# A change to a kernel

A Trainium2 kernel in Tile for eight cores. Each change is traced through the code before it is run; then its result is given, and at the end why.

## The reference

~~~python
import math
import jax, jax.numpy as jnp
from jax import lax
import numpy as np
D_MODEL = 1024
BATCH = 1
SEQ = 512
DEPTH = 1
CHUNK = 64
Q_BLOCK = 128
FOX_HEADS = 8
FOX_HEAD_DIM = 64
FOX_WIDTH = FOX_HEADS * FOX_HEAD_DIM
DIFF_HEADS = 4
DIFF_HALF_DIM = 64
DIFF_HEAD_DIM = 2 * DIFF_HALF_DIM
DIFF_WIDTH = DIFF_HEADS * DIFF_HEAD_DIM
MIX_WIDTH = FOX_WIDTH + DIFF_WIDTH
IN_COLS = 3 * FOX_WIDTH + FOX_HEADS + 3 * DIFF_WIDTH
PEER_HEADS = 8
PEER_N_KEYS = 128
PEER_N_EXPERTS = PEER_N_KEYS * PEER_N_KEYS
PEER_HALF_DIM = 128
PEER_QUERY_DIM = 2 * PEER_HALF_DIM
PEER_TOPK = 16
PEER_TOKEN_BLOCK = 128
RMS_EPS = 1e-6
kernel_name = "hybrid_fox_diffattn_peer_block"
def _rmsnorm(x, g):
    xf = x.astype(jnp.float32)
    y = xf * lax.rsqrt(jnp.mean(xf * xf, axis=-1, keepdims=True) + RMS_EPS)
    return (y * g.astype(jnp.float32)).astype(x.dtype)
def _alibi_slopes(n):
    return jnp.asarray([2.0 ** (-8.0 * (i + 1) / n) for i in range(n)], dtype=jnp.float32)
def _sweep(body, n_blocks):
    out = lax.map(body, jnp.arange(n_blocks))
    nb, b, h, qb, dv = out.shape
    return out.transpose(1, 0, 3, 2, 4).reshape(b, nb * qb, h * dv)
def _forgetting_attention(q, k, v, log_f):
    seq = q.shape[2]
    scale = FOX_HEAD_DIM ** -0.5
    c = jnp.cumsum(log_f, axis=-1)
    key_pos = jnp.arange(seq)
    def body(i):
        start = i * Q_BLOCK
        qb = lax.dynamic_slice_in_dim(q, start, Q_BLOCK, axis=2)
        cq = lax.dynamic_slice_in_dim(c, start, Q_BLOCK, axis=2)
        t = start + jnp.arange(Q_BLOCK)
        logits = (jnp.einsum('bhqd,bhkd->bhqk', qb, k).astype(jnp.float32) * scale
                  + (cq[..., :, None] - c[..., None, :]))
        mask = key_pos[None, :] <= t[:, None]
        p = jax.nn.softmax(jnp.where(mask, logits, -jnp.inf), axis=-1)
        return jnp.einsum('bhqk,bhkd->bhqd', p.astype(v.dtype), v)
    return _sweep(body, seq // Q_BLOCK)
def _differential_attention(q1, k1, q2, k2, v, lam, lambda_init, subln_g):
    seq = q1.shape[2]
    scale = DIFF_HALF_DIM ** -0.5
    slopes = _alibi_slopes(DIFF_HEADS)
    key_pos = jnp.arange(seq)
    def body(i):
        start = i * Q_BLOCK
        q1b = lax.dynamic_slice_in_dim(q1, start, Q_BLOCK, axis=2)
        q2b = lax.dynamic_slice_in_dim(q2, start, Q_BLOCK, axis=2)
        t = start + jnp.arange(Q_BLOCK)
        dist = jnp.abs(t[:, None] - key_pos[None, :]).astype(jnp.float32)
        alibi = -slopes[:, None, None] * dist[None]
        mask = (key_pos[None, :] // CHUNK) <= (t[:, None] // CHUNK)
        l1 = jnp.einsum('bhqd,bhkd->bhqk', q1b, k1).astype(jnp.float32) * scale + alibi
        l2 = jnp.einsum('bhqd,bhkd->bhqk', q2b, k2).astype(jnp.float32) * scale + alibi
        a1 = jax.nn.softmax(jnp.where(mask, l1, -jnp.inf), axis=-1)
        a2 = jax.nn.softmax(jnp.where(mask, l2, -jnp.inf), axis=-1)
        attn = a1 - lam * a2
        o = jnp.einsum('bhqk,bhkd->bhqd', attn.astype(v.dtype), v)
        return _rmsnorm(o, subln_g) * (1.0 - lambda_init)
    return _sweep(body, seq // Q_BLOCK)
def _peer(xn, w_q, sub_keys, u_tab, v_tab):
    b, s, d = xn.shape
    blocks = xn.reshape(-1, PEER_TOKEN_BLOCK, d)
    def body(xb):
        q = (xb @ w_q).reshape(PEER_TOKEN_BLOCK, PEER_HEADS, 2, PEER_HALF_DIM)
        sc = jnp.einsum('thpd,hpkd->thpk', q, sub_keys).astype(jnp.float32)
        s1, i1 = lax.top_k(sc[:, :, 0], PEER_TOPK)
        s2, i2 = lax.top_k(sc[:, :, 1], PEER_TOPK)
        cand = (s1[..., :, None] + s2[..., None, :]).reshape(PEER_TOKEN_BLOCK, PEER_HEADS, -1)
        cidx = (i1[..., :, None] * PEER_N_KEYS + i2[..., None, :]).reshape(PEER_TOKEN_BLOCK, PEER_HEADS, -1)
        top_s, pos = lax.top_k(cand, PEER_TOPK)
        eidx = jnp.take_along_axis(cidx, pos, axis=-1)
        g = jax.nn.softmax(top_s, axis=-1).astype(xb.dtype)
        u_sel = jnp.take(u_tab, eidx, axis=0)
        hid = jax.nn.gelu(jnp.einsum('thkd,td->thk', u_sel, xb), approximate=False) * g
        v_sel = jnp.take(v_tab, eidx, axis=0)
        return jnp.einsum('thk,thkd->td', hid, v_sel)
    return lax.map(body, blocks).reshape(b, s, d)
def setup_float32(seed: int = 0) -> dict:
    key = jax.random.key(0)
    ks = jax.random.split(key, 17)
    f32 = jnp.float32
    n = lambda k, shape, sc: jax.random.normal(k, shape, f32) * sc
    return {
        "x": n(ks[0], (BATCH, SEQ, D_MODEL), 1.0),
        "norm1_g": 1.0 + n(ks[1], (DEPTH, D_MODEL), 0.02),
        "w_in": n(ks[2], (DEPTH, D_MODEL, IN_COLS), D_MODEL ** -0.5),
        "b_f": 2.5 + n(ks[3], (DEPTH, FOX_HEADS), 0.5),
        "lambda_q1": n(ks[4], (DEPTH, DIFF_HALF_DIM), 0.1),
        "lambda_k1": n(ks[5], (DEPTH, DIFF_HALF_DIM), 0.1),
        "lambda_q2": n(ks[6], (DEPTH, DIFF_HALF_DIM), 0.1),
        "lambda_k2": n(ks[7], (DEPTH, DIFF_HALF_DIM), 0.1),
        "subln_g": 1.0 + n(ks[8], (DEPTH, DIFF_HEAD_DIM), 0.02),
        "w_out": n(ks[9], (DEPTH, MIX_WIDTH, D_MODEL), MIX_WIDTH ** -0.5),
        "norm2_g": 1.0 + n(ks[10], (DEPTH, D_MODEL), 0.02),
        "peer_w_q": n(ks[11], (DEPTH, D_MODEL, PEER_HEADS * PEER_QUERY_DIM), D_MODEL ** -0.5),
        "peer_sub_keys": n(ks[12], (DEPTH, PEER_HEADS, 2, PEER_N_KEYS, PEER_HALF_DIM), PEER_HALF_DIM ** -0.5),
        "peer_u": n(ks[13], (DEPTH, PEER_N_EXPERTS, D_MODEL), D_MODEL ** -0.5),
        "peer_v": n(ks[14], (DEPTH, PEER_N_EXPERTS, D_MODEL), 0.5),
        "final_g": 1.0 + n(ks[15], (D_MODEL,), 0.02),
    }
def reference_float32(x, norm1_g, w_in, b_f, lambda_q1, lambda_k1, lambda_q2, lambda_k2,
              subln_g, w_out, norm2_g, peer_w_q, peer_sub_keys, peer_u, peer_v, final_g):
    b, s, _ = x.shape
    split_pts = np.cumsum([FOX_WIDTH, FOX_WIDTH, FOX_WIDTH, FOX_HEADS, DIFF_WIDTH, DIFF_WIDTH])
    h = x
    for layer in range(DEPTH):
        xn = _rmsnorm(h, norm1_g[layer])
        proj = xn @ w_in[layer]
        qa, ka, va, fa, qb, kb, vb = jnp.split(proj, split_pts, axis=-1)
        heads_a = lambda t: t.reshape(b, s, FOX_HEADS, FOX_HEAD_DIM).transpose(0, 2, 1, 3)
        log_f = jax.nn.log_sigmoid((fa + b_f[layer]).astype(jnp.float32)).transpose(0, 2, 1)
        out_a = _forgetting_attention(heads_a(qa), heads_a(ka), heads_a(va), log_f)
        heads_b = lambda t: t.reshape(b, s, DIFF_HEADS, DIFF_HEAD_DIM).transpose(0, 2, 1, 3)
        qb_h, kb_h, vb_h = heads_b(qb), heads_b(kb), heads_b(vb)
        lambda_init = 0.8 - 0.6 * math.exp(-0.3 * layer)
        lam = (jnp.exp(jnp.sum(lambda_q1[layer].astype(jnp.float32) * lambda_k1[layer].astype(jnp.float32)))
               - jnp.exp(jnp.sum(lambda_q2[layer].astype(jnp.float32) * lambda_k2[layer].astype(jnp.float32)))
               + lambda_init)
        out_b = _differential_attention(
            qb_h[..., :DIFF_HALF_DIM], kb_h[..., :DIFF_HALF_DIM],
            qb_h[..., DIFF_HALF_DIM:], kb_h[..., DIFF_HALF_DIM:],
            vb_h, lam, lambda_init, subln_g[layer])
        mixed = jnp.concatenate([out_a, out_b], axis=-1)
        h = h + mixed @ w_out[layer]
        hn = _rmsnorm(h, norm2_g[layer])
        h = h + _peer(hn, peer_w_q[layer], peer_sub_keys[layer], peer_u[layer], peer_v[layer])
    return _rmsnorm(h, final_g)
_drawn_inputs = setup_float32
def setup_float32(seed=0):
    import zlib
    import numpy as np
    out = dict(_drawn_inputs(seed))
    spreads = {}
    factors = {}
    for name, (base, spread) in spreads.items():
        noise = np.random.default_rng([zlib.crc32(name.encode()), seed]).standard_normal(out[name].shape)
        drawn = base * np.exp(spread * noise) if base else spread * noise
        out[name] = __import__('jax').numpy.asarray(drawn.astype(out[name].dtype))
    for name, factor in factors.items():
        out[name] = (out[name] * factor).astype(out[name].dtype)
    return out
def setup_inputs():
    return {k: jnp.asarray(v).astype(jnp.bfloat16) for k, v in setup_float32(0).items()}
def reference(**inputs):
    out = reference_float32(**{k: v.astype(jnp.float32) for k, v in inputs.items()})
    return jax.tree.map(lambda v: v.astype(jnp.bfloat16), out)
~~~

## The kernel

This version passes the check below. Parts that the changes do not touch are left out, as marked.

~~~python
from concourse import mybir
import concourse.bass as bass
import ml_dtypes
from contextlib import ExitStack
import numpy as np
ALU = mybir.AluOpType
AF = mybir.ActivationFunctionType
# ... lines 8 to 13 stand in the diff
ALL = [list(range(8))]
RECTS = ((0, 1, 16), (1, 2, 8), (2, 4, 5), (4, 8, 3), (8, 16, 1))
NCAND = sum((b - a) * n for a, b, n in RECTS)
def input_shard_spec():
    s = ("core_a", "core_b", "hbm")
    return {
# ... lines 20 to 27 left out
def _consts():
    bf = ml_dtypes.bfloat16
    t = np.arange(128)
    tri = np.where(t[None, :] >= t[:, None], -8.0, 0.0).astype(np.float32)
# ... lines 32 to 38 left out
    exp8 = (s[None, :] == np.arange(8)[:, None]).astype(bf)
    dbias = np.zeros((8, 128, 768), np.float32)
    for r in range(8):
        head, par = r // 2, r % 2
        slope = 2.0 ** (-2 * (head + 1))
        for tile, off, n in ((par, 0, 256), (3 - par, 256, 512)):
# ... lines 45 to 47 left out
            dbias[r, :, off:off + n] = np.where(k // 64 <= q // 64, b, NEG)
# ... lines 49 to 52 left out
    cb[0:8, 256:384] = exp8
    return dict(cb=cb, tri=tri, m2=m2, sel=sel.astype(bf), dbias=dbias)
def kernel(tc, ins, outs):
    with tc.manual_schedule():
        _kernel(tc, ins, outs)
def _kernel(tc, ins, outs):
    nc = tc.nc
    V, S, T, P = nc.vector, nc.scalar, nc.tensor, nc.gpsimd
    dram = {k: nc.inline_tensor(v, name="c_" + k) for k, v in _consts().items()}
    X = mybir.AxisListType.X
    stack = ExitStack()
    block = {}
    def open_exchanges(dsts):
        stack.close()
        block["cc"] = stack.enter_context(tc.collective(replica_groups=ALL, shared_outs=dsts, sems=len(dsts)))
        block["n"] = 0
# ... lines 69 to 75 left out
    AG = "R p f -> S p R f"
    with tc.sbuf_pool(name="sb", bufs=1) as sb, tc.psum_pool(name="ps", bufs=1) as ps:
        cnt = [0]
        def bank(tag="a", bufs=4, shape=(128, 512), dt=F32):
            cnt[0] += 1
            return ps.tile(list(shape), dt, name=f"ps{cnt[0]}", tag=tag, bufs=bufs)
        def f2(name, shape=(128, 512), dt=F32):
            cnt[0] += 1
            return sb.tile(list(shape), dt, name=f"{name}_{cnt[0]}", tag="f2", bufs=8)
        def big(name, shape=(128, 8, 512)):
            return sb.tile(list(shape), BF, name=name, tag="t8", bufs=4)
        def small(name, n, dt=F32, bufs=4):
            cnt[0] += 1
            return sb.tile([128, n], dt, name=f"{name}_{cnt[0]}", tag=name, bufs=bufs)
# ... lines 90 to 97 stand in the diff
        for i, k in enumerate(("lambda_q1", "lambda_k1", "lambda_q2", "lambda_k2")):
            nc.sync.dma_start(lamr[:, i, :], ins[k][0:1, :].to_broadcast([128, 64]))
        rows = sb.tile([8, 128], BF, name="rows")
        P.dma_start(rows[:], ins["norm1_g"][0].rearrange("(k p) -> k p", p=128))
        pid = nc.sync.partition_id()
        warm = sb.tile([128, 512], BF, name="warm")
        V.memset(warm[:], 0.0)
        ones = sb.tile([128, 128], BF, name="ones")
        V.memset(ones[:], 1.0)
        def keep_warm(n):
            junk = bank("g", 2)
            for _ in range(n):
                T.matmul(junk[:], lhsT=ones[:], rhs=warm[:], start=True, stop=True)
        keep_warm(5)
        ident, neg, exp8 = cb[:, 0:128], cb[:, 128:256], cb[0:8, 256:384]
        rows2 = sb.tile([2, 128], BF, name="rows2")
        P.dma_start(rows2[0:1, :], ins["norm2_g"][0:1, :])
        P.dma_start(rows2[1:2, :], ins["subln_g"][0:1, :])
        fg8 = sb.tile([8, 128], BF, name="fg8")
        P.dma_start(fg8[:], ins["final_g"].rearrange("(k p) -> k p", p=128))
        W = sb.tile([128, 8, 577], BF, name="W", tag="w9", bufs=2)
        w = ins["w_in"][0]
        tri = sb.tile([128, 128], F32, name="tri")
        dmask = sb.tile([128, 768], F32, name="dmask", tag="eq", bufs=1)
# ... lines 122 to 132 stand in the diff
        skT = sb.tile([128, 256], BF, name="skT")
        nc.sync.dma_start(skT[:], ins["peer_sub_keys"][0, 0].rearrange("a k c -> (a k) c"), transpose=True)
        UT = [sb.tile([128, 8, 512], BF, name=f"UT{r}", tag="uv", bufs=5) for r in range(4)]
        def load_u(r):
            nc.sync.dma_start(UT[r][:], ins["peer_u"][0][r * 512:(r + 1) * 512, :], transpose=True)
        load_u(0)
# ... lines 139 to 141 left out
        def load_wq():
            V.memset(wod[:, :, 0:1], 0.0)
            V.memset(wq[:, :, 0:1], 0.0)
            nc.sync.dma_start(wod[:], ins["w_out"][0][512:1024, :].rearrange("(h p) c -> p h c", p=128))
            nc.sync.dma_start(wq[:], ins["peer_w_q"][0].rearrange("(k p) c -> p k c", p=128))
        sel = sb.tile([128, 8, 128], BF, name="sel")
        m2 = sb.tile([128, 128], F32, name="m2")
        Vt = [sb.tile([128, 4, 1024], BF, name=f"Vt{r}", tag="uv", bufs=5) for r in range(4)]
        def load_v(r):
            for j in range(4):
                i = r * 4 + j
                nc.sync.dma_start(Vt[r][:, j, :], ins["peer_v"][0][i * 128:(i + 1) * 128, :])
# ... lines 154 to 156 left out
        onef = sb.tile([128, 128], F32, name="onef")
        V.memset(onef[:], 1.0)
        vv = sb.tile([128, 4, 256], BF, name="vv")
        V.memset(vv[:, :, 0:64], 1.0)
        epst = sb.tile([128, 1], F32, name="epst")
        V.memset(epst[:], EPS)
        pv = V.partition_id()
        def rstd_of(out, src, scale):
            S.activation(out, src, AF.Ln, bias=epst[0:out.shape[0], :], scale=scale)
# ... lines 166 to 172 stand in the diff
        rbp = bank("s", 2)
        rb = f2("rb")
        xg = big("xg")
        def gain(k):
            V.tensor_scalar(xg[:, k, :], xT[:, k, :], gcol[:, k:k + 1], None, ALU.mult)
        def square(k, eng):
            if eng is S:
                S.activation(sq[:, k, :], xT[:, k, :], AF.Square)
            else:
                eng.tensor_tensor(sq[:, k, :], xT[:, k, :], xT[:, k, :], ALU.mult)
# ... lines 183 to 186 left out
        for k in range(8):
            if k < 4:
                square(k, S)
            elif k < 6:
                square(k, V)
        iotj = sb.tile([128, 128, 16], BF, name="iotj")
        P.iota(iotj[:], [[1, 128], [0, 16]], base=0, channel_multiplier=0, allow_small_or_imprecise_dtypes=True)
# ... lines 194 to 224 stand in the diff
        zf = sb.tile([128, 4], F32, name="zf")
        V.tensor_copy(rc[:], rcp[:, 0:4])
        V.tensor_tensor(zf[:], pf[:, 0:4], rc[:], ALU.mult)
        V.tensor_scalar(zf[:], zf[:], bfc[:, 0:1], None, ALU.add)
        az = sb.tile([128, 4], F32, name="az")
        V.scalar_tensor_tensor(az[:], zf[:], -1.0, zf[:], ALU.mult, ALU.max)
# ... lines 231 to 251 stand in the diff
        V.tensor_tensor(kd[:], pdk[:], rb[:], ALU.mult)
        qd = sb.tile([128, 2, 128], BF, name="qd")
        sl0 = (pv % 2) * 128
# ... lines 255 to 330 stand in the diff
            ops[h] = op, oz
        def fox_norm(h):
# ... lines 333 to 359 stand in the diff
        hnT = big("hnT")
        rs2 = sb.tile([128, 4], F32, name="rs2")
        rc2 = sb.tile([128, 4], F32, name="rc2")
        qhi = sb.tile([128, 2, 2, 256], BF, name="qhi")
        qlo = sb.tile([128, 2, 2, 256], BF, name="qlo")
        def project(h):
            hl = slice(h * 256, (h + 1) * 256)
            hp = [bank(), bank()]
            for r in range(8):
                for t in range(2):
                    T.matmul(hp[t][:, 0:128], lhsT=wof[t * 64:(t + 1) * 64, r, :], rhs=exg[h][t * 64:(t + 1) * 64, r, 0:128],
                             start=(r == 0), stop=False)
            for t in range(2):
                for r in range(8):
                    if (r % 2 if h == 0 else 1 - r % 2) == t:
                        T.matmul(hp[t][:, 0:128], lhsT=wod[:, r // 2, :], rhs=exg[h][:, r, 128:256], start=False, stop=(r >= 6))
                tl = slice(h * 256 + t * 128, h * 256 + (t + 1) * 128)
                V.tensor_tensor(hs[:, tl], hp[t][:, 0:128], xT[:, bass.ds(pv, 1), tl].rearrange("p a f -> p (a f)"), ALU.add)
            V.tensor_scalar(hgx[h][:, 0:256], hs[:, hl], gcol[:, 8:9], None, ALU.mult)
            hsq = sb.tile([128, 256], BF, name=f"hsq{h}")
            S.activation(hsq[:], hs[:, hl], AF.Square)
            sp2 = bank("g", 2)
            for t in range(2):
                T.matmul(sp2[:, t:t + 1], lhsT=hsq[:, t * 128:(t + 1) * 128], rhs=ones[:, 0:1], start=True, stop=True)
            V.tensor_copy(hgx[h][:, 256:258], sp2[:, 0:2])
            V.tensor_tensor(hgx[h][:, 258:260], sp2[:, 0:2], hgx[h][:, 256:258], ALU.subtract)
            exchange(hgT[:, h], hgx[h][:], AG)
        rbps, qps = {}, {}
        def renorm_a(h):
            cl = slice(2 * h, 2 * h + 2)
            V.tensor_reduce(rs2[:, cl], hgT[:, h, :, 256:260].rearrange("p r (a c) -> p c r a", a=2), mybir.AxisListType.XY, ALU.add)
            rstd_of(rs2[:, cl], rs2[:, cl], 1.0 / 1024)
            dgs = f2("dgs", (128, 2, 128))
            for t in range(2):
                V.tensor_scalar(dgs[:, t, :], identf[:], rs2[:, 2 * h + t:2 * h + t + 1], None, ALU.mult)
            rbps[h] = dgs
        def queries(h):
            hl = slice(h * 256, (h + 1) * 256)
            dgs = rbps[h]
            rbp2 = bank("g", 2)
            qps[h] = qp = bank("a", 4, (128, 2, 256))
            for p in range(2):
                for k in range(8):
                    T.matmul(qp[:, p, :], lhsT=wq[:, k, p * 128:(p + 1) * 128], rhs=hgT[:, h, k, 0:256], start=(k == 0), stop=(k == 7))
                if p == 0:
                    for t in range(2):
                        T.matmul(rbp2[:, t * 128:(t + 1) * 128], lhsT=onef[:], rhs=dgs[:, t, :], start=True, stop=True)
            hn = sb.tile([128, 256], BF, name=f"hn{h}")
            V.scalar_tensor_tensor(hn[:], hs[:, hl], gcol[:, 8:9], rbp2[:, 0:256], ALU.mult, ALU.mult)
            exchange(hnT[:, :, hl], hn[:], AG)
# ... lines 410 to 452 stand in the diff
        project(1)
        renorm_a(0)
        queries(0)
        renorm_a(1)
        queries_out(0)
        queries(1)
        V.tensor_scalar(rc2[:], rs2[:], 0.5, None, ALU.mult)
# ... lines 460 to 464 left out
        def scores(pair):
            sc = bank("s", 2, (128, 2, 2, 128))
            scs.append(sc)
            for h in range(2):
                sl = slice(h * 128, (h + 1) * 128)
                for p in range(2):
                    T.matmul(sc[:, h, p, :], lhsT=qhi[:, pair, p, sl], rhs=skT[:, p * 128:(p + 1) * 128], start=True, stop=False)
                    T.matmul(sc[:, h, p, :], lhsT=qlo[:, pair, p, sl], rhs=skT[:, p * 128:(p + 1) * 128], start=False, stop=True)
        S.preload_act_table_set("gelu_and_others")
        st_ = [dict() for _ in range(4)]
        def route_a(qq):
            d = st_[qq]
            sc = scs[qq // 2][:, qq % 2]
            m = sb.tile([128, 2, 16], F32, name=f"m{qq}", tag="m", bufs=2)
            ix = sb.tile([128, 2, 16], U32, name=f"ix{qq}", tag="ix", bufs=2)
            tmp = sb.tile([128, 2, 128], F32, name=f"tm{qq}", tag="tm", bufs=2)
            for p in range(2):
                V.max(m[:, p, 0:8], sc[:, p, :])
            for p in range(2):
                V.match_replace(tmp[:, p, :], m[:, p, 0:8], sc[:, p, :], -BIG)
# ... lines 485 to 490 left out
            ca = small("ca", NCAND, bufs=2)
            ce = small("ce", NCAND, bufs=2)
            cd = sb.tile([128, 2, 16], F32, name=f"cd{qq}", tag="cd", bufs=2)
            def rects(eng, dst, src):
                o = 0
                for a, b, n in RECTS:
                    eng.tensor_tensor(dst[:, o:o + (b - a) * n].rearrange("p (a n) -> p a n", n=n),
                                      src[:, 0, a:b].unsqueeze(2).to_broadcast([128, b - a, n]),
                                      src[:, 1, 0:n].unsqueeze(1).to_broadcast([128, b - a, n]), ALU.add)
                    o += (b - a) * n
            rects(V, ca, m)
            V.tensor_scalar(cd[:, 0, :], ix[:, 0, :], 128.0, None, ALU.mult)
            V.tensor_copy(cd[:, 1, :], ix[:, 1, :])
            rects(P, ce, cd)
            tv = small("tv", 16, bufs=2)
            ti = small("ti", 16, U32, 2)
            ca2 = small("ca2", NCAND, bufs=2)
            V.max(tv[:, 0:8], ca[:])
            V.match_replace(ca2[:], tv[:, 0:8], ca[:], -BIG)
            V.max_index(ti[:, 0:8], tv[:, 0:8], ca[:])
            V.max(tv[:, 8:16], ca2[:])
            dd = sb.tile([128, 4, 16], F32, name=f"d{qq}", tag="d", bufs=2)
            V.max_index(ti[:, 8:16], tv[:, 8:16], ca2[:])
            V.tensor_scalar(dd[:, 0, :], tv[:], tv[:, 0:1], None, ALU.subtract)
            S.activation(dd[:, 1, :], dd[:, 0, :], AF.Tanh, scale=rc2[:, qq:qq + 1])
            tf = small("tf", 16, BF, 2)
            V.tensor_copy(tf[:], ti[:])
            eq = sb.tile([128, NCAND, 16], BF, name=f"eq{qq}", tag="eqb", bufs=1)
            V.tensor_tensor(eq[:], iotc[:], tf[:].unsqueeze(1).to_broadcast([128, NCAND, 16]), ALU.is_equal)
            ep = sb.tile([128, NCAND, 16], F32, name=f"ep{qq}", tag="eq", bufs=1)
            P.tensor_tensor(ep[:], eq[:], ce[:].unsqueeze(2).to_broadcast([128, NCAND, 16]), ALU.mult)
            z = small("z", 2, bufs=2)
            pk = sb.tile([128, 3, 16], BF, name=f"pk{qq}", tag="pk", bufs=2)
            V.tensor_scalar(dd[:, 2, :], dd[:, 1, :], -1.0, 1.0, ALU.mult, ALU.add)
            V.reciprocal(dd[:, 2, :], dd[:, 2, :])
            V.scalar_tensor_tensor(dd[:, 3, :], dd[:, 1, :], 1.0, dd[:, 2, :], ALU.add, ALU.mult, accum_out=z[:, 0:1])
            V.reciprocal(z[:, 1:2], z[:, 0:1])
            V.tensor_scalar(pk[:, 2, :], dd[:, 3, :], z[:, 1:2], None, ALU.mult)
# ... lines 529 to 538 left out
        def send_routes(qq):
            tp = bank("g", 2, (128, 4, 128), BF)
# ... lines 541 to 544 left out
            exchange(own[:].rearrange("p a b -> p (a b)"), pkT[:], "R (w k) (S u) -> S (R k) (w u)", True, sizes=dict(u=16, k=16))
            st_[qq]["own"] = own
        def onehots(qq):
            own = st_[qq]["own"]
            def bc(i):
                return own[:, i, :].unsqueeze(1).to_broadcast([128, 128, 16])
            AB = sb.tile([128, 2, 128, 16], BF, name=f"AB{qq}", tag="w9", bufs=2)
# ... lines 552 to 554 left out
            V.tensor_tensor(A, A, bc(2), ALU.mult)
            st_[qq]["AB"] = (A, B)
        def gates(qq, cs):
            A, B = st_[qq]["AB"]
            if 0 in cs:
                st_[qq]["Gs"] = sb.tile([128, 128, 16], BF, name=f"Gs{qq}", tag="Gs", bufs=2)
            Gs = st_[qq]["Gs"]
            for c in cs:
                gp = bank("g", 2, (128, 4, 128))
                for u in range(4):
                    T.matmul(gp[:, u, :], lhsT=B[:, :, c * 4 + u], rhs=A[:, :, c * 4 + u], start=True, stop=True)
                S.activation(Gs[:, :, c * 4:(c + 1) * 4], gp[:].rearrange("p u i -> p i u"), AF.Copy)
            if 3 in cs:
                Gr = Grs[qq]
                exchange(Gr[:], Gs[:].rearrange("p (c i) u -> p c (i u)", c=8), "R p S f -> S p R f", True)
                st_[qq]["Gr"] = Gr
        hid = [big("hid0"), big("hid1")]
        def hidden(i):
            hh = bank()
            for k in range(8):
                T.matmul(hh[:], lhsT=UT[i // 4][:, k, (i % 4) * 128:(i % 4 + 1) * 128], rhs=hnT[:, k, :], start=(k == 0), stop=(k == 7))
            S.activation(hid[i // 8][:, i % 8, :], hh[:], AF.Gelu)
        def gate_hidden(qq, z):
            gv = st_[qq]["Gr"][:].rearrange("p R (i u) -> p i R u", u=16)
            hv = hid[z][:, :, qq * 128:(qq + 1) * 128].rearrange("p i (R u) -> p i R u", R=8)
            V.tensor_tensor(hv, hv, gv[:, z * 8:(z + 1) * 8], ALU.mult)
        def residual():
            htp = bank()
            for qq in range(4):
                T.transpose(htp[:, qq * 128:(qq + 1) * 128], hs[:, qq * 128:(qq + 1) * 128], identf[:])
            hts = f2("hts")
            S.activation(hts[:], htp[:], AF.Copy)
            exchange(hown[:].rearrange("p a b -> p (a b)"), hts[:], "R (S u) f -> S (R u) f", True, sizes=dict(u=16))
        def outputs(qq, half):
            sl = slice(qq * 128, (qq + 1) * 128)
            hl = slice(half * 512, (half + 1) * 512)
            if half == 0:
                st_[qq]["os"] = f2("os", (128, 1024), BF)
                st_[qq]["rv"] = rvs[qq]
            osb, rv = st_[qq]["os"], st_[qq]["rv"]
            ov = bank()
            for i in range(16):
                T.matmul(ov[:], lhsT=hid[i // 8][:, i % 8, sl], rhs=Vt[i // 4][:, i % 4, hl], start=(i == 0), stop=(i == 15))
            S.activation(osb[:, hl], ov[:], AF.Copy)
            if qq == 3:
                exchange(rv[:, hl], osb[:, hl], "R (S u) d -> S (R u) d", True, sizes=dict(u=16))
            elif half == 1:
                exchange(rv[:], osb[:], "R (S u) d -> S (R u) d", True, sizes=dict(u=16))
        def finish_a(qq):
            rv = st_[qq]["rv"]
            pr = bank("s", 2)
            for s in range(8):
                T.matmul(pr[:, 0:128], lhsT=sel[:, s, :], rhs=rv[:, s * 128:(s + 1) * 128], start=(s == 0), stop=(s == 7))
            h2 = small("h2", 128, bufs=2)
            V.tensor_tensor(h2[:], pr[:, 0:128], hown[:, qq, :], ALU.add)
            s2 = small("s2", 2, bufs=2)
            jk = small("jk", 128, bufs=2)
            S.activation(jk[:], h2[:], AF.Square, accum_out=s2[:, 0:1])
            st_[qq].update(h2=h2, s2=s2)
        def finish_b(qq):
            sl = slice(qq * 128, (qq + 1) * 128)
            h2, s2 = st_[qq]["h2"], st_[qq]["s2"]
            pm = bank("s", 2)
            T.matmul(pm[:, 0:1], lhsT=m2[:], rhs=s2[:, 0:1], start=True, stop=True)
            rstd_of(s2[:, 1:2], pm[:, 0:1], 1.0)
            y = small("y", 128, BF, 2)
            V.scalar_tensor_tensor(y[:], h2[:], s2[:, 1:2], fgs[:], ALU.mult, ALU.mult)
            yg = ygs[qq]
            exchange(yg[:], y[:], "R (s u) d -> S (R u) (s d)", sizes=dict(u=16))
# ... lines 624 to 643 stand in the diff
                if i in (3, 7, 11):
                    load_v(i // 4 + 1)
# ... lines 646 to 651 stand in the diff
        route_b(1)
        onehots(0)
        hid_range(8, 9)
        send_routes(1)
        gates(0, (0, 1))
        hid_range(9, 10)
# ... lines 658 to 671 left out
        S.preload_act_table_set("natural_log_exp_and_others")
# ... lines 673 to 703 left out
~~~

## The check

Each version is built for the chip and then run in the instruction-level simulator with its race detector on. The run must end, and the outputs must be finite and agree with the reference within bounds. A version can fail by a data race, a semaphore race, a deadlock, NaN or inf, wrong values, a read of memory that it has not written, or a refusal by the build. The simulator fills memory that was never written with NaN and refuses most reads of bytes that still belong to an earlier tile. Tile gives a tile its slot at its first write; tiles of one tag take their slots in the order in which the code first writes them, while other ready work may be reordered; a deadlock over slots is found when the kernel is built.

## Change 1, to the kernel above

~~~diff
--- before.py
+++ after.py
@@ -8,6 +8,7 @@
 BF = mybir.dt.bfloat16
 F32 = mybir.dt.float32
 U32 = mybir.dt.uint32
+F16 = mybir.dt.float16
 EPS = 1e-6
 BIG = 3e38
 NEG = -1e30
@@ -90,8 +91,8 @@
         xT = big("xT")
         cb = sb.tile([128, 384], BF, name="cb")
         S.dma_start(cb[:], dram["cb"][:, :])
+        S.dma_start(xT[:], ins["x"][0], transpose=True)
         S.preload_act_table_set("natural_log_exp_and_others")
-        S.dma_start(xT[:], ins["x"][0], transpose=True)
         bfc = sb.tile([128, 1], BF, name="bfc")
         nc.sync.dma_start(bfc[:], ins["b_f"][0:1, :].to_broadcast([128, 1]))
         lamr = sb.tile([128, 4, 64], BF, name="lamr")
@@ -122,11 +123,10 @@
         def load_w(*parts):
             for o, src, n in parts:
                 nc.sync.dma_start(W[:, :, o:o + n], w[:, bass.ds(src, n)].rearrange("(k p) c -> p k c", p=128))
-        load_w((0, pid * 64, 64), (64, pid * 64 + 512, 64), (576, pid + 1536, 1))
+        load_w((576, pid + 1536, 1), (0, pid * 64, 64), (64, pid * 64 + 512, 64), (256, (pid // 2) * 128 + 2056, 128))
         nc.sync.dma_start(tri[:], dram["tri"][:, :])
-        load_w((256, (pid // 2) * 128 + 2056, 128), (128, (pid // 2) * 128 + 1544, 128), (384, pid * 64 + 1024, 64))
+        load_w((128, (pid // 2) * 128 + 1544, 128), (384, pid * 64 + 1024, 64), (448, (pid // 2) * 128 + 2568, 128))
         nc.sync.dma_start(dmask[:], dram["dbias"][bass.ds(pid, 1)].rearrange("a p f -> (a p) f"))
-        load_w((448, (pid // 2) * 128 + 2568, 128))
         wof = sb.tile([128, 8, 128], BF, name="wof")
         for t in range(2):
             nc.sync.dma_start(wof[t * 64:(t + 1) * 64], ins["w_out"][0][0:512, :].rearrange("(h p) c -> p h c", p=64))
@@ -166,7 +166,7 @@
             S.activation(out, out, AF.Exp, scale=-0.5)
         pt = bank("s", 2)
         T.matmul(pt[:, 0:8], lhsT=rows[:], rhs=ident[0:8, 0:8], start=True, stop=True)
-        keep_warm(9)
+        keep_warm(13)
         gcol = sb.tile([128, 10], F32, name="gcol")
         V.tensor_copy(gcol[:, 0:8], pt[:, 0:8])
         sq = big("sq")
@@ -194,31 +194,40 @@
         iotc = sb.tile([128, NCAND, 16], BF, name="iotc")
         P.iota(iotc[:], [[1, NCAND], [0, 16]], base=0, channel_multiplier=0, allow_small_or_imprecise_dtypes=True)
         pqk = bank()
+        pf = bank("g", 2)
+        T.matmul(pf[:, 0:4], lhsT=ones[:], rhs=warm[:, 0:4], start=True, stop=False, skip_group_check=True)
+        def forget(ks):
+            for k in ks:
+                for tt in range(4):
+                    T.matmul(pf[:, tt:tt + 1], lhsT=xg[:, k, tt * 128:(tt + 1) * 128], rhs=W[:, k, 576:577], start=False,
+                             stop=(k == 7), skip_group_check=True)
         def qk(ks):
             for k in ks:
                 T.matmul(pqk[:], lhsT=W[:, k, 0:128], rhs=xg[:, k, :], start=(k == 0), stop=(k == 7))
         def sums(ks):
             for k in ks:
-                T.matmul(rbp[:], lhsT=ones[:], rhs=sq[:, k, :], start=(k == 0), stop=(k == 7))
-        sums((0, 1))
-        qk(range(5))
-        sums((2, 6, 4, 3, 5, 7))
-        qk(range(5, 8))
-        pf = bank("g", 2)
-        for tt in range(4):
-            for k in range(8):
-                T.matmul(pf[:, tt:tt + 1], lhsT=xg[:, k, tt * 128:(tt + 1) * 128], rhs=W[:, k, 576:577], start=(k == 0), stop=(k == 7))
+                T.matmul(rbp[:], lhsT=ones[:], rhs=sq[:, k, :], start=(k == 0), stop=(k == 4))
+        forget((0, 1))
+        sums((0,))
+        forget((2, 3))
+        sums((1,))
+        forget((4, 5))
+        sums((6, 2))
+        forget((6, 7))
+        qk(range(3))
+        sums((3, 7, 5, 4))
+        qk(range(3, 8))
         rstd_of(rb[:], rbp[:], 1.0 / 1024)
         identf = sb.tile([128, 128], F32, name="identf")
-        def project_in(o):
-            p = bank()
-            for k in range(8):
+        def project_in(p, o, ks=range(8)):
+            for k in ks:
                 T.matmul(p[:], lhsT=W[:, k, o:o + 128], rhs=xg[:, k, :], start=(k == 0), stop=(k == 7))
-            return p
+        pdk, pdq = bank(), bank()
+        project_in(pdk, 256, (0, 1, 2))
         rcp = bank("g", 2)
         for t in range(4):
             T.matmul(rcp[:, t:t + 1], lhsT=rb[0:1, t * 128:(t + 1) * 128], rhs=onef[0:1, 0:1], start=True, stop=True)
-        pdk = project_in(256)
+        project_in(pdk, 256, range(3, 8))
         qT = sb.tile([64, 512], BF, name="qT")
         kT = sb.tile([64, 512], BF, name="kT")
         rc = sb.tile([128, 4], F32, name="rc")
@@ -231,21 +240,21 @@
         S.activation(az[:], az[:], AF.Exp, scale=-1.0)
         S.activation(az[:], az[:], AF.Ln, bias=1.0)
         V.tensor_tensor(qT[:], pqk[0:64, :], rb[0:64, :], ALU.mult)
-        lf = sb.tile([128, 7], F32, name="lf")
+        lf = sb.tile([128, 8], F32, name="lf")
         V.scalar_tensor_tensor(lf[:, 0:4], zf[:], 0.0, az[:], ALU.min, ALU.subtract)
-        V.tensor_scalar(lf[:, 4:5], lf[:, 0:1], -8.0, None, ALU.mult)
+        V.tensor_scalar(lf[:, 5:6], lf[:, 0:1], -8.0, None, ALU.mult)
         for i in (1, 2):
-            V.scalar_tensor_tensor(lf[:, 4 + i:5 + i], lf[:, i:i + 1], -8.0, lf[:, 3 + i:4 + i], ALU.mult, ALU.add)
+            V.scalar_tensor_tensor(lf[:, 5 + i:6 + i], lf[:, i:i + 1], -8.0, lf[:, 4 + i:5 + i], ALU.mult, ALU.add)
+        scratch = sb.tile([128, 2304], F32, name="scratch", tag="w9", bufs=2)
+        gate, cpr = scratch[:, 0:512], scratch[:, 512:1024]
+        for tt in range(4):
+            V.tensor_scalar(cpr[:, tt * 128:(tt + 1) * 128], tri[:], lf[:, tt:tt + 1], lf[:, 4 + tt:5 + tt] if tt else 0.0, ALU.mult, ALU.add)
         V.tensor_tensor(kT[:], pqk[64:128, :], rb[64:128, :], ALU.mult)
+        project_in(pdq, 128, (0, 1, 2, 3))
         cp = bank("s", 2)
-        for tt in range(4):
-            sl = slice(tt * 128, (tt + 1) * 128)
-            T.matmul(cp[:, sl], lhsT=lf[:, tt:tt + 1].to_broadcast([128, 128]), rhs=tri[:], start=True, stop=(tt == 0))
-            if tt:
-                T.matmul(cp[:, sl], lhsT=lf[:, 3 + tt:4 + tt].to_broadcast([128, 128]), rhs=onef[:], start=False, stop=True)
-        gate = f2("gate")
-        S.activation(gate[:], cp[:], AF.Copy)
-        pdq = project_in(128)
+        T.matmul(cp[:], lhsT=onef[:], rhs=cpr, start=True, stop=True)
+        project_in(pdq, 128, (4, 5, 6, 7))
+        S.activation(gate, cp[:], AF.Copy)
         pt2 = bank("g", 2)
         T.matmul(pt2[:, 0:2], lhsT=rows2[:], rhs=ident[0:2, 0:2], start=True, stop=True)
         kd = sb.tile([128, 512], BF, name="kd")
@@ -255,76 +264,89 @@
         sl1 = 384 - (pv % 2) * 128
         V.tensor_tensor(qd[:, 0, :], pdq[:, bass.ds(sl0, 128)], rb[:, bass.ds(sl0, 128)], ALU.mult)
         V.tensor_tensor(qd[:, 1, :], pdq[:, bass.ds(sl1, 128)], rb[:, bass.ds(sl1, 128)], ALU.mult)
-        def late_vectors():
+        sgcol = sb.tile([128, 1], F32, name="sgcol")
+        lamt = sb.tile([128, 1], F32, name="lamt")
+        lam = lamt[:, 0:1]
+        lj = scratch[:, 1024:1152].rearrange("p (a b) -> p a b", a=2)
+        l2 = sb.tile([128, 2], F32, name="l2")
+        def late_a():
             V.tensor_copy(gcol[:, 8:10], pt2[:, 0:2])
             V.tensor_scalar(sgcol[:], gcol[:, 9:10], 1.0 - 0.2, None, ALU.mult)
             for i in range(2):
                 V.tensor_tensor(lj[:, i, :], lamr[:, 2 * i, :], lamr[:, 2 * i + 1, :], ALU.mult)
-            V.tensor_reduce(l2[:], lj[:], X, ALU.add)
+            V.tensor_reduce(l2[:], lj, X, ALU.add)
             S.activation(l2[:], l2[:], AF.Exp)
-        sgcol = sb.tile([128, 1], F32, name="sgcol")
-        lamt = sb.tile([128, 1], F32, name="lamt")
-        lam = lamt[:, 0:1]
-        lj = sb.tile([128, 2, 64], F32, name="lj")
-        l2 = sb.tile([128, 2], F32, name="l2")
-        def values(tt, tag, bufs):
-            pvf = bank(tag, bufs)
+        def late_b():
+            V.scalar_tensor_tensor(lam, l2[:, 1:2], -(0.8 - 0.6), l2[:, 0:1], ALU.add, ALU.subtract)
+        ident16 = sb.tile([128, 128], F16, name="ident16")
+        V.tensor_copy(ident16[:], ident)
+        nb2 = {"a": 4, "s": 2, "g": 2}
+        fsp, fes, dsp, dps, dfs, dgs_, tps, pvs = {}, {}, {}, {}, {}, {}, {}, {}
+        pT0 = sb.tile([128, 3, 128], BF, name="pT0", tag="Gs", bufs=2)
+        pT1 = sb.tile([128, 4, 2, 128], BF, name="pT1", tag="Gs", bufs=2)
+        def val(tt, tag):
+            pvs[tt] = bank(tag, nb2[tag])
             for k in range(8):
-                T.matmul(pvf[:, 0:192], lhsT=xg[:, k, tt * 128:(tt + 1) * 128], rhs=W[:, k, 384:576], start=(k == 0), stop=(k == 7))
-            S.activation(vv[:, tt, 64:256], pvf[:, 0:192], AF.Copy, scale=rc[:, tt:tt + 1])
-        pT = sb.tile([128, 4, 512], BF, name="pT", tag="Gs", bufs=2)
-        fsp, fes, dsp, dfs = {}, {}, {}, {}
-        def fox_scores(tt, tag="a"):
+                T.matmul(pvs[tt][:, 0:192], lhsT=xg[:, k, tt * 128:(tt + 1) * 128], rhs=W[:, k, 384:576], start=(k == 0), stop=(k == 7))
+        def val_out(tt):
+            S.activation(vv[:, tt, 64:256], pvs[tt][:, 0:192], AF.Copy, scale=rc[:, tt:tt + 1])
+        def fox_scores(tt, tag):
             n = (tt + 1) * 128
-            fsp[tt] = sp = bank(tag, 4 if tag == "a" else 2)
+            fsp[tt] = sp = bank(tag, nb2[tag])
             T.matmul(sp[:, 0:n], lhsT=qT[:, tt * 128:n], rhs=kT[:, 0:n], start=True, stop=False, skip_group_check=True)
             T.matmul(sp[:, tt * 128:n], lhsT=ident, rhs=neg, start=False, stop=True, skip_group_check=True)
         def diff_scores(s_, n, tag):
             for c in range(2):
-                dsp[s_, c] = bank(tag, 4 if tag == "a" else 2)
+                dsp[s_, c] = bank(tag, nb2[tag])
                 T.matmul(dsp[s_, c][:, 0:n], lhsT=qd[c * 64:(c + 1) * 64, s_, :], rhs=kd[c * 64:(c + 1) * 64, 0:n], start=True, stop=True)
-        def fox_exp(tt):
+        def fox_max(tt):
             n = (tt + 1) * 128
             e = f2(f"ef{tt}")
             st = small("st", 4, bufs=8)
             V.tensor_tensor_reduce(out=e[:, 0:n], in0=fsp[tt][:, 0:n], in1=gate[:, 0:n], scale=-0.125, scalar=BIG, op0=ALU.add, op1=ALU.min,
                                    accum_out=st[:, 0:1])
+            fes[tt] = e, st
+        def fox_exp(tt):
+            n = (tt + 1) * 128
+            e, st = fes[tt]
             fes[tt] = pb = small("pb", 512, BF, 4)
             S.activation(pb[:, 0:n], e[:, 0:n], AF.Exp, scale=-1.0, bias=st[:, 0:1])
-        def diff_exp(s_, n, off, cs=(0, 1)):
-            for c in cs:
-                e = f2(f"ed{s_}{c}")
-                st = small("st", 4, bufs=8)
-                V.tensor_tensor_reduce(out=e[:, 0:n], in0=dsp[s_, c][:, 0:n], in1=dmask[:, off:off + n], scale=-0.125, scalar=BIG,
-                                       op0=ALU.add, op1=ALU.min, accum_out=st[:, 0:1])
-                S.activation(e[:, 0:n], e[:, 0:n], AF.Exp, scale=-1.0, bias=st[:, 0:1], accum_out=st[:, 1:2])
-                dfs[s_, c] = e, st
-        def fox_transpose(tt):
-            tp = bank("a", 4, (128, 4, 128), BF)
+        def diff_max(s_, c, n, off):
+            e = f2(f"ed{s_}{c}")
+            st = small("st", 4, bufs=8)
+            V.tensor_tensor_reduce(out=e[:, 0:n], in0=dsp[s_, c][:, 0:n], in1=dmask[:, off:off + n], scale=-0.125, scalar=BIG,
+                                   op0=ALU.add, op1=ALU.min, accum_out=st[:, 0:1])
+            dfs[s_, c] = e, st
+        def diff_exp(s_, c, n):
+            e, st = dfs[s_, c]
+            dps[s_, c] = p = f2(f"pd{s_}{c}", (128, 512), F16)
+            S.activation(p[:, 0:n], e[:, 0:n], AF.Exp, scale=-1.0, bias=st[:, 0:1], accum_out=st[:, 1:2])
+        def diff_scale(s_):
+            for c in range(2):
+                st = dfs[s_, c][1]
+                V.reciprocal(st[:, 2:3], st[:, 1:2])
+                dgs_[s_, c] = d = small("dg16", 128, F16, 4)
+                if c:
+                    V.tensor_tensor(st[:, 2:3], st[:, 2:3], lam, ALU.mult)
+                V.tensor_scalar(d[:], ident16[:], st[:, 2:3], None, ALU.mult)
+        def fox_transpose(tt, tp, o):
             for kb in range(tt + 1):
-                T.transpose(tp[:, kb, :], fes[tt][:, kb * 128:(kb + 1) * 128], ident)
-            V.tensor_copy(pT[:, 0:tt + 1, tt * 128:(tt + 1) * 128], tp[:, 0:tt + 1, :])
-        def diff_weights(s, n):
-            (e1, s1), (e2, s2) = dfs[s, 0], dfs[s, 1]
-            if s == 0:
-                V.scalar_tensor_tensor(lam, l2[:, 0:1], 0.8 - 0.6, l2[:, 1:2], ALU.add, ALU.subtract)
-            V.reciprocal(s1[:, 2:3], s1[:, 1:2])
-            V.reciprocal(s2[:, 2:3], s2[:, 1:2])
-            V.tensor_tensor(s2[:, 3:4], s2[:, 2:3], lam, ALU.mult)
-            V.tensor_scalar(e2[:, 0:n], e2[:, 0:n], s2[:, 3:4], None, ALU.mult)
-            pb = small("pb", 512, BF, 4)
-            V.scalar_tensor_tensor(pb[:, 0:n], e1[:, 0:n], s1[:, 2:3], e2[:, 0:n], ALU.mult, ALU.subtract)
-            return pb
+                T.transpose(tp[:, o + kb, :], fes[tt][:, kb * 128:(kb + 1) * 128], ident)
         exs = [sb.tile([128, 256], BF, name=f"exs{h}") for h in range(2)]
         exg = [sb.tile([128, 8, 256], BF, name=f"exg{h}", tag="Gr", bufs=4) for h in range(2)]
-        ops = {}
-        def fox_av(h):
-            ops[h] = op = bank()
-            last = 2 * h + 1
-            for kb in range(last + 1):
-                lo = max(kb, 2 * h) * 128
-                T.matmul(op[:, lo - h * 256:256], lhsT=vv[:, kb, 0:128], rhs=pT[:, kb, lo:h * 256 + 256], start=(kb == 0),
-                         stop=(kb == last), skip_group_check=True)
+        ops, pds, ods, rsds, osqs = {}, {}, {}, {}, {}
+        def fox_av(h, tag):
+            ops[h] = op = bank(tag, nb2[tag])
+            if h == 0:
+                T.matmul(op[:, 0:256], lhsT=vv[:, 0, 0:128], rhs=pT0[:, 0:2, :], start=True, stop=False, skip_group_check=True)
+                T.matmul(op[:, 128:256], lhsT=vv[:, 1, 0:128], rhs=pT0[:, 2, :], start=False, stop=True, skip_group_check=True)
+            else:
+                for kb in range(4):
+                    lo = 0 if kb < 3 else 1
+                    T.matmul(op[:, lo * 128:256], lhsT=vv[:, kb, 0:128], rhs=pT1[:, kb, lo:2, :], start=(kb == 0), stop=(kb == 3),
+                             skip_group_check=True)
+        def fox_inv(h):
+            op = ops[h]
             oz = sb.tile([128, 256], F32, name=f"oz{h}", tag="oz", bufs=1)
             S.activation(oz[64:128, 0:256], op[0:64, 0:256], AF.Ln)
             S.activation(oz[64:128, 0:256], oz[64:128, 0:256], AF.Exp, scale=-1.0)
@@ -333,27 +355,30 @@
             op, oz = ops[h]
             for t in range(2):
                 V.tensor_tensor(exs[h][t * 64:(t + 1) * 64, 0:128], op[64:128, t * 128:(t + 1) * 128], oz[64:128, t * 128:(t + 1) * 128], ALU.mult)
-        pds, ods, rsds = {}, {}, {}
-        def diff_transpose(s, n, pb, copy):
+        def diff_transpose(s_, n, tag):
+            tps[s_] = tp = bank(tag, nb2[tag], (128, 4, 128))
+            for kb in range(n // 128):
+                for c in range(2):
+                    T.matmul(tp[:, kb, :], lhsT=dps[s_, c][:, kb * 128:(kb + 1) * 128], rhs=dgs_[s_, c][:], start=(c == 0), stop=(c == 1))
+        def diff_out(s_, n):
             nb = n // 128
-            tp = bank("g", 2, (128, 4, 128), BF)
+            pds[s_] = pd = sb.tile([128, 4, 128], BF, name=f"pd{s_}", tag="pd", bufs=2)
+            V.tensor_copy(pd[:, 0:nb, :], tps[s_][:, 0:nb, :])
+        def diff_av(s_, n, tag):
+            nb = n // 128
+            ods[s_] = od = bank(tag, nb2[tag])
             for kb in range(nb):
-                T.transpose(tp[:, kb, :], pb[:, kb * 128:(kb + 1) * 128], ident)
-            pds[s] = pd = sb.tile([128, 4, 128], BF, name=f"pd{s}", tag="pd", bufs=2)
-            copy(pd[:, 0:nb, :], tp[:, 0:nb, :])
-        def diff_av(s, n):
-            nb = n // 128
-            ods[s] = od = bank()
-            for kb in range(nb):
-                T.matmul(od[:, 0:128], lhsT=vv[:, kb, 128:256], rhs=pds[s][:, kb, :], start=(kb == 0), stop=(kb == nb - 1))
-            osq = sb.tile([128, 128], BF, name=f"osq{s}")
-            S.activation(osq[:], od[:, 0:128], AF.Square)
-            ssp = bank("g", 2)
+                T.matmul(od[:, 0:128], lhsT=vv[:, kb, 128:256], rhs=pds[s_][:, kb, :], start=(kb == 0), stop=(kb == nb - 1))
+        def diff_square(s_, tag):
+            osq = sb.tile([128, 128], BF, name=f"osq{s_}")
+            S.activation(osq[:], ods[s_][:, 0:128], AF.Square)
+            osqs[s_] = ssp = bank(tag, nb2[tag])
             T.matmul(ssp[:, 0:128], lhsT=ones[:], rhs=osq[:], start=True, stop=True)
-            rsds[s] = rsd = sb.tile([128, 128], F32, name=f"rsd{s}")
-            rstd_of(rsd[:], ssp[:, 0:128], 1.0 / 128)
-        def diff_norm(s):
-            V.scalar_tensor_tensor(exs[s][:, 128:256], ods[s][:, 0:128], sgcol[:, 0:1], rsds[s][:], ALU.mult, ALU.mult)
+        def diff_rstd(s_):
+            rsds[s_] = rsd = sb.tile([128, 128], F32, name=f"rsd{s_}")
+            rstd_of(rsd[:], osqs[s_][:, 0:128], 1.0 / 128)
+        def diff_norm(s_):
+            V.scalar_tensor_tensor(exs[s_][:, 128:256], ods[s_][:, 0:128], sgcol[:, 0:1], rsds[s_][:], ALU.mult, ALU.mult)
         hs = f2("hs")
         hgx = [sb.tile([128, 260], BF, name=f"hgx{h}") for h in range(2)]
         hgT = big("hgT", (128, 2, 8, 260))
@@ -410,43 +435,71 @@
         def queries_out(h):
             S.activation(qhi[:, h], qps[h][:], AF.Copy)
             V.tensor_tensor(qlo[:, h], qps[h][:], qhi[:, h], ALU.subtract)
-        fox_scores(0)
+        fox_scores(0, "a")
         diff_scores(0, 256, "g")
-        fox_scores(1)
+        fox_scores(1, "a")
+        fox_max(0)
         fox_exp(0)
-        diff_exp(0, 256, 0)
+        diff_max(0, 0, 256, 0)
+        diff_exp(0, 0, 256)
+        diff_max(0, 1, 256, 0)
+        diff_exp(0, 1, 256)
+        fox_max(1)
         fox_exp(1)
-        values(0, "s", 2)
-        late_vectors()
-        values(1, "s", 2)
+        val(0, "s")
+        val(1, "s")
         diff_scores(1, 512, "a")
-        fox_transpose(0)
-        w0 = diff_weights(0, 256)
-        fox_transpose(1)
-        diff_exp(1, 512, 256, (0,))
-        diff_transpose(0, 256, w0, V.tensor_copy)
-        fox_av(0)
-        diff_exp(1, 512, 256, (1,))
-        fox_scores(2)
-        fox_scores(3)
-        diff_av(0, 256)
+        late_a()
+        val_out(0)
+        val_out(1)
+        diff_max(1, 0, 512, 256)
+        late_b()
+        diff_scale(0)
+        diff_exp(1, 0, 512)
+        tp0 = bank("a", 4, (128, 4, 128), BF)
+        fox_transpose(0, tp0, 0)
+        fox_transpose(1, tp0, 1)
+        V.tensor_copy(pT0[:], tp0[:, 0:3, :])
+        diff_transpose(0, 256, "a")
+        diff_out(0, 256)
+        diff_max(1, 1, 512, 256)
+        fox_av(0, "g")
+        diff_av(0, 256, "g")
+        fox_inv(0)
+        diff_square(0, "s")
+        fox_scores(2, "a")
+        fox_scores(3, "a")
         fox_norm(0)
-        fox_exp(2)
+        diff_rstd(0)
+        fox_max(2)
         diff_norm(0)
         open_exchanges([exg[0][:], exg[1][:], hgT[:, 0], hgT[:, 1], hnT[:, :, 0:256], hnT[:, :, 256:512]])
         exchange(exg[0][:], exs[0][:], AG)
         load_wq()
-        values(2, "a", 4)
-        values(3, "a", 4)
+        diff_exp(1, 1, 512)
+        fox_exp(2)
+        fox_max(3)
+        diff_scale(1)
         fox_exp(3)
-        w1 = diff_weights(1, 512)
-        fox_transpose(2)
-        diff_transpose(1, 512, w1, lambda o, i: S.activation(o, i, AF.Copy))
-        fox_transpose(3)
-        diff_av(1, 512)
-        fox_av(1)
+        val(2, "s")
+        val(3, "s")
+        val_out(2)
+        val_out(3)
+        diff_transpose(1, 512, "a")
+        tp2 = bank("a", 4, (128, 4, 128), BF)
+        fox_transpose(2, tp2, 0)
+        tp3 = bank("a", 4, (128, 4, 128), BF)
+        fox_transpose(3, tp3, 0)
+        diff_out(1, 512)
+        V.tensor_copy(pT1[:, 0:3, 0, :], tp2[:, 0:3, :])
+        V.tensor_copy(pT1[:, :, 1, :], tp3[:])
+        diff_av(1, 512, "g")
+        diff_square(1, "s")
+        fox_av(1, "g")
+        diff_rstd(1)
+        fox_inv(1)
+        diff_norm(1)
         fox_norm(1)
-        diff_norm(1)
         exchange(exg[1][:], exs[1][:], AG)
         V.tensor_copy(identf[:], ident)
         project(0)
@@ -624,20 +677,16 @@
             nc.sync.dma_start(outs[0][0][sl, :], yg[:])
         scores(0)
         scores(1)
+        fgp = bank("g", 2)
+        T.matmul(fgp[:, 0:128], lhsT=exp8, rhs=fg8[:], start=True, stop=True)
+        fgs = sb.tile([128, 128], F32, name="fgs")
+        S.activation(fgs[:], fgp[:, 0:128], AF.Copy)
         hown = sb.tile([128, 4, 128], F32, name="hown")
         owns = [sb.tile([128, 3, 16], BF, name=f"own{q}") for q in range(4)]
         Grs = [sb.tile([128, 8, 256], BF, name=f"Gr{q}", tag="Gr", bufs=4) for q in range(4)]
         rvs = [sb.tile([128, 1024], BF, name=f"rv{q}") for q in range(4)]
         ygs = [sb.tile([128, 1024], BF, name=f"yg{q}") for q in range(4)]
         flat = "p a b -> p (a b)"
-        open_exchanges([hown[:].rearrange(flat), owns[0][:].rearrange(flat), owns[1][:].rearrange(flat), Grs[0][:],
-                        owns[2][:].rearrange(flat), Grs[1][:], owns[3][:].rearrange(flat), rvs[0][:], Grs[2][:], rvs[1][:], Grs[3][:],
-                        ygs[0][:], rvs[2][:], ygs[1][:], rvs[3][:, 0:512], ygs[2][:], rvs[3][:, 512:1024], ygs[3][:]])
-        fgp = bank("g", 2)
-        T.matmul(fgp[:, 0:128], lhsT=exp8, rhs=fg8[:], start=True, stop=True)
-        fgs = sb.tile([128, 128], F32, name="fgs")
-        S.activation(fgs[:], fgp[:, 0:128], AF.Copy)
-        residual()
         def hid_range(a, b):
             for i in range(a, b):
                 hidden(i)
@@ -646,6 +695,10 @@
         route_a(0)
         hid_range(0, 5)
         route_b(0)
+        open_exchanges([hown[:].rearrange(flat), owns[0][:].rearrange(flat), owns[1][:].rearrange(flat), Grs[0][:],
+                        owns[2][:].rearrange(flat), Grs[1][:], owns[3][:].rearrange(flat), rvs[0][:], Grs[2][:], rvs[1][:], Grs[3][:],
+                        ygs[0][:], rvs[2][:], ygs[1][:], rvs[3][:, 0:512], ygs[2][:], rvs[3][:, 512:1024], ygs[3][:]])
+        residual()
         send_routes(0)
         route_a(1)
         hid_range(5, 8)
~~~

### Trace

1. Hunks in diff order.
- Adds `F16`; moves the ACT table preload behind the `xT` DMA.
- `load_w`: the same W column ranges, reordered.
- `keep_warm(13)`.
- `pf` (tag g) gets a zero-start matmul; `forget`/`qk`/`sums` interleave; `rbp` stops at k==4.
- `project_in` takes a bank; `pdk`, `pdq` are tag a.
- `lf` has 8 columns; `scratch` (tag w9) holds `gate`, `cpr`, `lj`; `cp` becomes one fp32 matmul.
- `late_a`/`late_b` with lam negated; `ident16`, `dg16`, f16 `pd` tiles (tag f2); `pT0`, `pT1` (tag Gs).
- Attention is split into max, exp, transpose, av and norm, with new order and bank tags.
- The second `open_exchanges` and `residual()` move after `route_b(0)`; `fgp` moves up.

2. W coverage. The ranges are 576:577, 0:64, 64:128, 256:384, then 128:256, 384:448, 448:576. Together they are 0:577 with no gap. `forget` reads column 576, `qk` 0:128, `project_in` 256:384 and 128:256, `val` 384:576. Every read has a load issued before it in code, and Tile makes the semaphores.

3. `pf` accumulation. `T.matmul(pf[:, 0:4], lhsT=ones[:], rhs=warm[:, 0:4], start=True` writes zeros, since `V.memset(warm[:], 0.0)`. Could a later start clear the bits of another column? All 32 forget matmuls have `start=False`. The Trainium skill's PSUM page says a matmul without first_mm adds where the bit is set; the zero matmul set the bits for columns 0..3 in all four quadrants. Each column gets k = 0..7 from `forget((0,1))`, `(2,3)`, `(4,5)`, `(6,7)`. The sums are right.

4. `rbp`. The order is 0, 1, 6, 2, 3, 7, 5, 4: eight distinct k, start at 0 first, stop at 4 last. `pqk` gets `range(3)`, then 3..7. `pdk` gets 0..2, then 3..7; `pdq` 0..3, then 4..7. Other groups interleaved with them are in other banks.

5. Gate arithmetic. `lf[:,5] = -8*lf0`. At i=1, `lf[:,6] = -8*lf1 + lf5`; at i=2, `lf[:,7] = -8*lf2 + lf6`. cpr block tt is `tri*lf[tt] + lf[4+tt]`: tt=1 takes column 5, tt=3 takes column 7, and tt=0 takes the immediate 0.0. Column 4 is never written: is it read? The conditional `if tt else 0.0` avoids it. Summing over partitions through `onef` gives -8 times the running sum plus the earlier blocks, matching the removed pair of matmuls. Both pointer scalars are fp32; N is 512 fp32, one bank.

6. `scratch` is 2304*4 = 9216 bytes against W's 8*577*2 = 9232, so w9 does not grow. gate is 0:512, cpr 512:1024, lj 1024:1152: disjoint. W and scratch hold the two slots until `val(3)` and `fox_max(3)`; AB0 is first written much later. The tags of `wod` and `wq` are in left-out lines, so nothing rests on them. The growth elsewhere is ident16 256 plus dg16 1024 minus lj 512, below 1 KiB.

7. Tag g order: junk, junk, pf, rcp, pt2, dsp00, dsp01, over two slots. dsp01 needs pt2 or dsp00 released, and pt2's reader `V.tensor_copy(gcol[:, 8:10], pt2[:, 0:2])` sits in `late_a`, after `diff_max(0, 1, ...)` in code. Does VectorE wait on itself through PE? The copy needs only pt2, and gcol has a slot already. `tc.manual_schedule()` keeps VectorE in the written order, so the copy stays behind `diff_max(0, 1, ...)`; but dsp01 can take the slot of dsp00, whose reader `diff_max(0, 0, ...)` comes before both. The suspected cycle is not forced.

8. Remaining g: fox_av(0) takes dsp01's slot after `diff_max(0,1)`, diff_av(0) takes pt2's after the copy in `late_a`. diff_av(1) takes fox_av(0)'s after `fox_inv(0)` and `fox_norm(0)`, fox_av(1) takes diff_av(0)'s after `diff_square(0)` and `diff_norm(0)`. All these readers stand earlier in code.

9. Tag s: pt, rbp, cp, val0 (rbp's slot), val1 (cp's), ssp0 after `val_out(0)`, val2 after `val_out(1)`, val3 after `diff_rstd(0)`, ssp1 after `val_out(2)`. Tag a: pqk, pdk, pdq, fsp0, fsp1, dsp10, dsp11, tp0 (after fox_max(0)), tps0 (after fox_max(1)), fsp2 (after diff_max(1,0)), fsp3 (after tp0's copy to `pT0`), tps1, tp2, tp3 (after fox_max(2)). Every release precedes the taker in code.

10. Tag f2 order, 8 slots: rb, ef0, ed00, pd00, ed01, pd01, ef1, ed10, then pd10 takes rb's, ed11 ef0's, ef2 ed00's. pd11 and ef3 follow; pd00/pd01 are freed by `diff_transpose(0)`. st uses 8 of 8, pb 4 of 4, dg16 4 of 4.

11. Diff values. `lam` is `(l2[1] - 0.2) - l2[0]`, the negative of lambda. For c=1 the diagonal is -lambda/sum, for c=0 1/sum. The two matmuls add `p1/s1 - lambda*p2/s2`, already transposed. f16 holds p ≤ 1 after the max shift, and 1/sum is at least about 1/512, in normal range. accum_out is fp32. Both operands are f16, output fp32, 4*128*4 = 2048 bytes, one bank. Each kb's group ends before the next start, so bit clears do not harm it.

12. Fox. tp0 holds (q0,k0), (q1,k0), (q1,k1), copied to `pT0[:]`. The first matmul covers q0 and q1 with k0, the second q1 with k1. pT1: tp2 fills kb 0..2 at 0, tp3 fills kb 0..3 at 1. The hole `pT1[:, 3, 0]` is skipped by `lo = 0 if kb < 3 else 1`. Is `rhs=pT0[:, 0:2, :]` ([128,2,128]) against `op[:, 0:256]` legal? The counts agree at 256 and the dims are contiguous; the Trainium skill does not say whether a builder compares shapes. An operand is a start and step/count pairs, so the hardware form is sound. This stays a risk.

13. `fox_inv` reads `ops[h]` as a bank, then `ops[h] = op, oz` feeds `fox_norm`. oz has one slot, and `fox_norm(0)` precedes `fox_inv(1)`.

14. Exchanges. hown is the first destination and `residual()` is still the first exchange printed after the open, followed by `send_routes(0)`. `hidden` now reads hnT while the first set is open, as `project` does with exg and `renorm_a` with hgT. hid0 needs a t8 slot: xg's is free after `val(3)`. Grs take exg's slots only after `project(1)`. route_b's body is partly left out, so the absence of an exchange there is unseen.

15. No step forces a failure. The riskiest access is the accumulation into `pf` and the matmuls with a 3-D rhs; the first is closed by the zero matmul with `start=True`, the second has equal counts. The version is expected to pass, with residual doubt on slot ordering in g and on a builder shape check.

Verdict before the run: it passes the check (chance of passing: 77 in 100).

### Result

The version passed the check.

## Why change 1 passed

A near version gave wrong values:

~~~text
AssertionError: relative error 3.408821e-02 > 2e-2
assert 0.034088214431789304 < 0.02
~~~

From that version to this one:

~~~diff
--- before.py
+++ after.py
@@ -196,8 +196,9 @@
         pqk = bank()
         pf = bank("g", 2)
+        T.matmul(pf[:, 0:4], lhsT=ones[:], rhs=warm[:, 0:4], start=True, stop=False, skip_group_check=True)
         def forget(ks):
             for k in ks:
                 for tt in range(4):
-                    T.matmul(pf[:, tt:tt + 1], lhsT=xg[:, k, tt * 128:(tt + 1) * 128], rhs=W[:, k, 576:577], start=(k == 0),
+                    T.matmul(pf[:, tt:tt + 1], lhsT=xg[:, k, tt * 128:(tt + 1) * 128], rhs=W[:, k, 576:577], start=False,
                              stop=(k == 7), skip_group_check=True)
         def qk(ks):
~~~

The easiest place to break was `pf`: four columns of one PSUM bank accumulate at once, because `forget` runs `for tt in range(4)` inside `for k in ks`. The Trainium skill's PSUM page gives the rule: a first_mm matmul clears the has_written bits of the whole 2 KiB bank in the quadrants it writes, not only its own columns, and a later matmul without first_mm overwrites where the bit is clear.

The near version used `start=(k == 0)`. At k=0 the starts for tt=1, 2 and 3 each cleared the earlier columns' bits. At k=1 columns 0, 1 and 2 were therefore overwritten and lost their k=0 term, 128 of the 1024 rows contracted; column 3 kept its sum. Those columns feed `zf`, `lf` and `gate`, hence finite values and `relative error 3.408821e-02 > 2e-2`. The message gives only the error; the column by column loss is derived, not printed.

In the passing version `T.matmul(pf[:, 0:4], lhsT=ones[:], rhs=warm[:, 0:4], start=True, ...` is the only start among the matmuls into `pf`. It writes zeros, since `V.memset(warm[:], 0.0)`, and sets all four columns' bits, so all 32 `start=False` matmuls add. Before change 1 the loop ran k inside tt, so each column was finished before the next start cleared its bit.

On a chip. No chip run of this version is shown, and a pass in the simulator leaves that open.

The trace in hindsight. The forecast was right. Step 3 decided it: it asked whether a start could clear another column's bits and closed that with the zero matmul and the 32 `start=False` matmuls. The pass settles for the build and the simulator the doubts of steps 7 and 12: the g slot of `dsp[0, 1]` caused no deadlock, and `rhs=pT0[:, 0:2, :]` against `op[:, 0:256]` was accepted. Step 7 dismissed its cycle because dsp01 can take the slot of dsp00. Steps 6 and 14 touched left-out lines (the tags of `wod` and `wq`, the body of `route_b`) and rested no finding on them.

To carry over. When a change interchanges loops so that several accumulation groups are open in one PSUM bank and quadrant, check that at most the first matmul there carries the start flag and that every column's first add then meets either a clear bit or a zero already written.
